# A change to a kernel

A Trainium2 kernel in raw Bass for eight cores. Each change is traced through the code before it is run; then its result is given, and at the end why.

## The inputs

From the reference program:

~~~python
D_MODEL = 1024
BATCH = 1
SEQ = 1024
DEPTH = 2
N_MIXERS = 4
HEAD_DIM = 64
N_HEADS = D_MODEL // HEAD_DIM
D_FF = 4 * D_MODEL
Q_BLOCK = 128
ROPE_THETA = 500000.0
ROT_DIM = HEAD_DIM // 4
RMS_EPS = 1e-6
NEG_INF = -1e30
FORCE_SCORE = 1e9
POOL_WINDOWS = (2, 4, 8, 16)
POOL_GROUP = D_MODEL // len(POOL_WINDOWS)
CONV_WIDTH = 3
NSA_KV_HEADS = 4
NSA_GROUP = N_HEADS // NSA_KV_HEADS
CMP_BLOCK = 32
CMP_STRIDE = 16
SLC_BLOCK = 64
SLC_TOPK = 16
WIN = 512
CMP_HIDDEN = 256
kernel_name = "hybrid_fox_pool_conv_nsa_trunk"
~~~

The reference program's inputs, by name, type and shape, before any split over the cores:

~~~text
x: float32 [1, 1024, 1024]
positions: int32 [1024]
l0_norm_mix: float32 [1024]
l0_fox_w_qkv: float32 [1024, 3072]
l0_fox_w_f: float32 [1024, 16]
l0_fox_b_f: float32 [16]
l0_fox_w_o: float32 [1024, 1024]
l0_norm_mlp: float32 [1024]
l0_mlp_w1: float32 [1024, 4096]
l0_mlp_w2: float32 [4096, 1024]
l1_norm_mix: float32 [1024]
l1_pool_w: float32 [4, 256, 256]
l1_pool_scale: float32 [1024]
l1_norm_mlp: float32 [1024]
l1_mlp_w1: float32 [1024, 4096]
l1_mlp_w2: float32 [4096, 1024]
l2_norm_mix: float32 [1024]
l2_conv_w_in: float32 [1024, 3072]
l2_conv_w: float32 [3, 1024]
l2_conv_w_out: float32 [1024, 1024]
l2_norm_mlp: float32 [1024]
l2_mlp_w1: float32 [1024, 4096]
l2_mlp_w2: float32 [4096, 1024]
l3_norm_mix: float32 [1024]
l3_nsa_w_in: float32 [1024, 2608]
l3_nsa_cmp_pe_k: float32 [32, 64]
l3_nsa_cmp_w1_k: float32 [2048, 256]
l3_nsa_cmp_w2_k: float32 [256, 64]
l3_nsa_cmp_pe_v: float32 [32, 64]
l3_nsa_cmp_w1_v: float32 [2048, 256]
l3_nsa_cmp_w2_v: float32 [256, 64]
l3_nsa_w_o: float32 [1024, 1024]
l3_norm_mlp: float32 [1024]
l3_mlp_w1: float32 [1024, 4096]
l3_mlp_w2: float32 [4096, 1024]
final_norm: float32 [1024]
~~~

## The kernel

This version passes the check below. Parts that the changes do not touch are left out, as marked.

~~~python
from contextlib import ExitStack
import numpy as np
import concourse.bass as bass
from concourse import mybir
F32 = mybir.dt.float32
F32R = mybir.dt.float32r
ACT = mybir.ActivationFunctionType
ALU = mybir.AluOpType
CORES = 8
T = 1024
D = 1024
P = 128
KD = D // P
HEADS = 16
HD = 64
PAIRS = HEADS // 2
FF = 4096
NF = FF // P
WINDOWS = (2, 4, 8, 16)
HALO = max(WINDOWS)
OWN = T // CORES
QN = OWN + HALO
Q2 = 2 * QN
# ... lines 24 to 31 stand in the diff
SCALE = HD ** -0.5
EPS = 1e-6
# ... lines 34 to 40 stand in the diff
STAT_AT = 14
O_EARLY = 2
O_AHEAD = 5
O_LAST = 4
GROUP = HALF // P
STACK = (slice(0, HALO), slice(32, 32 + HALO), slice(64, 64 + HALO))
# ... lines 47 to 55 left out
FIRST_LIMIT = 8
FIRST_AHEAD = 2
UP1_AHEAD = 15
TAIL_AHEAD = 8
def unit_order():
# ... lines 61 to 69 stand in the diff
        order += [("dn0", j, part) for part in range(NF // KD)]
        if j == POOL_AT:
            order.append(("pool", 0))
    order.append(("pool", 1))
    order += [("up1", c, kk) for kk in range(KPAIRS) for c in range(FIRST_GROUPS)]
    for c in range(FIRST_GROUPS, GROUPS):
        order += [("up1", c, kk) for kk in range(KPAIRS)]
        if c > FIRST_GROUPS:
            order += [("dn1", (c - FIRST_GROUPS - 1) * GROUP + i) for i in range(GROUP)]
    order += [("dn1", f) for f in range((GROUPS - FIRST_GROUPS - 1) * GROUP, NF)]
    return order
UNITS = unit_order()
U = {name: n for n, name in enumerate(UNITS)}
FIRST_B = U["o", 0]
UP1_ORDER = [name for name in UNITS if name[0] == "up1"]
def build(nc, weights, w_vg, x_t, x_own, b_f, gains, pool_scale, key_cols, mask, tri_in, ident_in, band_in, band_halo_in,
          gain_out, out):
    ctx = ExitStack()
    with ctx:
        def sem(name):
            return ctx.enter_context(nc.semaphore(name))
        base = (nc.sbuf_base + 31) // 32 * 32
        ctx.enter_context(nc.sbuf_tensor("arena", [P, ARENA // 4], F32))
        def at(name, shape, dt, off):
            return nc.alloc_sbuf_tensor_at(name, shape, dt, offset=base + off)
# ... lines 95 to 107 left out
        xr = at("residual", [P, KD * QN], F32, 7 * KB)
        sq_r = at("residual_squares", [P, KD * QN], F32, 7 * KB + 4608)
        GT = NT * HEADS
        tri, gate_z, gate_l, gate_a, gate_e = (at(n, [P, GT], F32, 7 * KB + 512 * i) for i, n in enumerate(
            ("lower_triangle", "gate_z", "gate_l", "gate_a", "gate_earlier")))
        keys_sb = at("key_cols", [P, 2 * NT], F32, 7 * KB + 2560)
        bf_sb = at("b_f", [P, HEADS], F32, 7 * KB + 2624)
# ... lines 115 to 121 stand in the diff
        RA = 112 * KB
        LP = 144 * KB
        x_stage = [at(f"x_stage{k}", [P, T], F32, LP + 4 * KB * k) for k in range(KD)]
        vg_raw = at("w_vg_raw", [P, KD * VG], F32, RA)
# ... lines 126 to 132 stand in the diff
        q_sb = [at(f"queries{i}", [P, QN], F32, HT + 576 * i) for i in range(2)]
        SC = HT + 4608
        sum_tmp = at("sum_tmp", [P, NT * Q2 // 2], F32, SC)
        max_all = at("max_all", [P, Q2], F32, SC + 4608)
        rstd_row = at("rstd_row", [P, QN], F32, SC + 5760)
# ... lines 138 to 141 left out
        idle_in = at("idle_operand", [P, HALF], F32, SC + 1024)
# ... lines 143 to 154 left out
        y_nat = at("y_nat", [P, D], F32, HT + 4 * KB)
        S2 = 198 * KB
# ... lines 157 to 159 left out
        z_stack = [at(f"pool_z_halo_parts{g}", [STACKED, 2 * P], F32R, off) for g, off in enumerate(
            (S2 + 1152, S2 + 3200, S2 + 6400, 1536))]
        y_sq = at("y_squares", [P, HALF], F32, S2)
        st_row = at("rstd_own_row", [P, QN], F32, S2 + 5760)
        st_ms = at("own_mean_square", [P, QN], F32, 1536)
# ... lines 165 to 180 stand in the diff
        ident_s, mask_s, gains_s, bf_s, tri_s = (sem(n) for n in ("ident_in", "mask_in", "gains_in", "bf_in", "tri_in"))
        keys_s, pscale_s, band_s, band_halo_s, xr_s, gout_s = (sem(n) for n in (
            "keys_in", "pscale_in", "band_in", "band_halo_in", "residual_in", "gain_row_in"))
        x_in = [sem(f"x_in{i}") for i in range(len(X_PIECES))]
        vg_in = [sem(f"w_vg_in{i}") for i in range(KD)]
        vg_hi_done, vg_lo_done = sem("w_vg_hi"), sem("w_vg_lo")
        w_in_a = [sem(f"w_in_a{i}") for i in range(RING_A)]
        w_in_b = [sem(f"w_in_b{i}") for i in range(RING_B)]
        w_hi, w_lo, dn0_used, up1_used, dn1_used = (sem(n) for n in ("w_hi", "w_lo", "dn0_used", "up1_used", "dn1_used"))
        consts_ready, e_zeroed, masked = sem("consts_ready"), sem("e_zeroed"), sem("masked")
        xg_hi, xg_lo, sq_done, sq_added = sem("xg_hi"), sem("xg_lo"), sem("sq_done"), sem("sq_added")
        stat_full, ms_done, rt_done, newton, rstd_done = (sem(n) for n in ("stat_full", "ms_done", "rt_done", "newton",
                                                                            "rstd_done"))
        diag_done, row_full, row_done = sem("diag_done"), sem("row_full"), sem("row_done")
        gate_step, gate_act = sem("gate_step"), sem("gate_act")
        col_full, ncol_done = sem("col_full"), sem("ncol_done")
        proj_full = sem("proj_full")
        v_done = sem("v_done")
        scale_done, k_done = sem("scale_done"), sem("k_done")
        q_half_done, q_step = sem("q_half_done"), sem("q_step")
        s_full, s_used, idle_ready = sem("s_full"), sem("s_used"), sem("idle_ready")
        max_step, max_done, sub_done, exp_done = sem("max_step"), sem("max_done"), sem("sub_done"), sem("exp_done")
        sum_step, sum_full, inv_done = sem("sum_step"), sem("sum_full"), sem("inv_done")
        pv_full, o_done, o_hi_done, o_lo_done = sem("pv_full"), sem("o_done"), sem("o_hi_done"), sem("o_lo_done")
        o_full, dn0_full, z_full = sem("o_full"), sem("dn0_full"), sem("z_full")
        x1_step, x2_step, x3_done = sem("x1_step"), sem("x2_step"), sem("x3_done")
        h_hi, h_lo, g_hi, g_lo, m_hi, m_lo = (sem(n) for n in ("h_hi", "h_lo", "g_hi", "g_lo", "m_hi", "m_lo"))
        sq1_step, sq2_done, sq2_added, sq3_done = (sem(n) for n in ("sq1_step", "sq2_done", "sq2_added", "sq3_done"))
        o_stat, dn0_stat, pool_stat = sem("o_stat"), sem("dn0_stat"), sem("pool_stat")
        inv1_step, inv3_step = sem("inv1_step"), sem("inv3_step")
        up_full, up_half, up_sum, up_relu, up_sq, hid_hi, hid_lo = (sem(n) for n in (
            "up_full", "up_half", "up_sum", "up_relu", "up_sq", "hid_hi", "hid_lo"))
        stacks_zeroed = sem("stacks_zeroed")
        z_hi_done, z_lo_done, z_twice_done, band_hi_done, band_lo_done, pooled = (sem(n) for n in (
            "z_hi_done", "z_lo_done", "z_twice_done", "band_hi_done", "band_lo_done", "pooled"))
        nat_full, nat_done = sem("nat_full"), sem("nat_done")
        relu1, sq1, turned, hid1_hi, hid1_lo = (sem(n) for n in ("relu1", "relu1_squared", "turned", "hid1_hi", "hid1_lo"))
        dn_full, y_sum, ss_done, fin_step, fin_rt = (sem(n) for n in ("dn_full", "y_sum", "ss_done", "fin_step", "fin_rt"))
        y_gain, y_done = sem("y_gain"), [sem(f"y_done{i}") for i in range(2)]
        y_out = [sem(f"y_out{i}") for i in range(2)]
        block = ctx.enter_context(nc.Block())
# ... lines 222 to 234 stand in the diff
                proj_banks.append(K1_BANK)
            elif name[0] == "v":
                proj_banks.append(LATER_V_BANKS[name[2]])
            else:
                proj_banks.append(9 - next(b for b in reversed(proj_banks) if b in (4, 5)))
        def proj_bank(n):
            return proj_banks[n]
        PV_BANKS, SUM_BANKS = [6] * (PAIRS - 1) + [4], [6] * (PAIRS - 1) + [5]
        def score_psum(t, half):
            return bank(t // 2 % 2 * 2 + half)[:, t % 2 * QN:(t % 2 + 1) * QN]
# ... lines 245 to 253 left out
        SS = VG + 16
        def xr_cols(j, first=0):
# ... lines 256 to 261 left out
        def used(u):
            name = UNITS[u]
            what = name[0]
            if what in "vkq":
                last = {"v": ("v", name[1], NT - 1), "k": ("k", name[1], 1), "q": name}[what]
                return proj_full, PROJ[last] + 1
            if what == "o":
                return o_full, name[1] + 1
            if what == "up0":
                return up_full, name[1] // 2 + 1
            if what == "dn0":
                parts = NF // KD - 1
                return (dn0_used, parts * name[1] + name[2] + 1) if name[2] < parts else (dn0_full, name[1] + 1)
            if what == "pool":
                return z_full, 2 * name[1] + 2
            if what == "up1":
                return up1_used, UP1_ORDER.index(name) + 1
            return dn1_used, name[1] + 1
        def split_limits():
# ... lines 281 to 291 left out
            limits["up1", FIRST_GROUPS - 1] = limits["first"] + FIRST_AHEAD
            for c in range(FIRST_GROUPS, GROUPS):
                limits["up1", c] = U["up1", c, KPAIRS - 1] + 1 + UP1_AHEAD
            limits["up1", GROUPS - 1] = U["dn1", (GROUPS - FIRST_GROUPS - 1) * GROUP] + TAIL_AHEAD
            for c in range(GROUPS - FIRST_GROUPS, GROUPS):
                limits["tail", c] = limits["up1", GROUPS - 1] + GROUP * (c - GROUPS + FIRST_GROUPS + 1)
            limits["tail", GROUPS - 1] = len(UNITS)
            return limits
        LIMIT = split_limits()
        @block.sync
# ... lines 302 to 321 stand in the diff
                        sp.wait_ge(proj_full, len(proj))
                    elif b < RING_B:
                        sp.wait_ge(pv_full, PAIRS)
                    else:
                        sp.wait_ge(*used(u - RING_B))
                    s = w_in_b[b % RING_B]
                sp.dma_start(slot_of(u)[0][:, :], weights[u]).then_inc(s, 16)
            for n, (k, c0, c1) in enumerate(X_PIECES):
                sp.dma_start(x_stage[k][:, c0:c1], x_t[k][:, c0:c1]).then_inc(x_in[n], 16)
                if k:
                    c = slice(k * VG, (k + 1) * VG)
                    sp.dma_start(vg_raw[:, c], w_vg[k]).then_inc(vg_in[k], 16)
            load_unit(0)
            sp.dma_start(ident[:, :], ident_in).then_inc(ident_s, 16)
            sp.dma_start(mask_sb[:, :], mask).then_inc(mask_s, 16)
            sp.dma_start(bf_sb[:, :], b_f.to_broadcast([P, HEADS])).then_inc(bf_s, 16)
            sp.dma_start(keys_sb[:, :], key_cols).then_inc(keys_s, 16)
            sp.dma_start(tri[:, :], tri_in).then_inc(tri_s, 16)
            sp.dma_start(pscale_sb[:, :], pool_scale).then_inc(pscale_s, 16)
            sp.dma_start(band[:, :], band_in).then_inc(band_s, 16)
            sp.dma_start(band_halo[:, :], band_halo_in).then_inc(band_halo_s, 16)
            for u in range(1, RING_A):
                load_unit(u)
            for u in range(RING_A, len(UNITS)):
                load_unit(u)
                if u == RING_A + 1:
                    sp.wait_ge(ncol_done, 1)
                    sp.dma_start(xr[:, :], x_own).then_inc(xr_s, 16)
                if u == U["up1", FIRST_GROUPS, 0]:
                    sp.wait_ge(dn0_full, KD)
                    sp.dma_start(gain_row[:, :], gain_out.to_broadcast([P, D])).then_inc(gout_s, 16)
            for i in range(2):
                sp.wait_ge(y_done[i], 1)
                sp.dma_start(out[:, i * HALF:(i + 1) * HALF], y_nat[:, i * HALF:(i + 1) * HALF]).then_inc(y_out[i], 16)
            for i in range(2):
                sp.wait_ge(y_out[i], 16)
        @block.gpsimd
        def _(gp):
            gp.memset(ones[:, :], 1.0).then_inc(consts_ready, 1)
            gp.memset(idle_in[:, :], 1.0).then_inc(idle_ready, 1)
            gp.memset(gate_e[:, 0:HEADS], 0.0).then_inc(e_zeroed, 1)
            for p in range(PAIRS):
                gp.wait_ge(max_step, 3 * p + 3)
                gp.partition_all_reduce(max_all[:, :], max_tmp[p % 2][:, 0:Q2], P, bass.bass_isa.ReduceOp.max).then_inc(max_done, 1)
# ... lines 366 to 380 left out
                else:
                    gp.wait_ge(sq2_added, j - 1)
                gp.wait_ge(sq2_done, j + 1)
                gp.tensor_tensor(sq_r[:, 0:QN], sq_r[:, 0:QN], sq_r[:, j * QN:(j + 1) * QN], ALU.add).then_inc(sq2_added, 1)
            gp.wait_ge(dn0_full, KD)
# ... lines 386 to 392 stand in the diff
        @block.scalar
        def _(act):
            split_at = [0]
            def split_until(n):
                for u in range(split_at[0], min(n, len(UNITS))):
                    raw, _, hi = slot_of(u)
                    split_wait(act, u)
                    act.activation(hi[:, :], raw[:, :], ACT.Copy).then_inc(w_hi, 1)
                    split_at[0] = u + 1
            def root(i, n, ms, rt):
                act.wait_ge(ms_done, i + 1)
                act.activation(rt[:, 0:n], ms[:, 0:n], ACT.Sqrt).then_inc(rt_done, 1)
            def v_part(q, t):
                n = PROJ["v", q, t]
# ... lines 407 to 415 stand in the diff
                act.wait_ge(proj_full, n + 1)
                act.activation(k_sb[:, c * HALF:(c + 1) * HALF], bank(proj_bank(n)), ACT.Copy).then_inc(k_done, 1)
            def q_halves(p):
                n = PROJ["q", p]
# ... lines 420 to 422 left out
                act.activation(q_half[:, :], ps[:, proj_bank(n) * HALF + QN:proj_bank(n) * HALF + Q2], ACT.Copy).then_inc(q_half_done, 1)
            act.dma_start(gain_sb[:, :], gains).then_inc(gains_s, 16)
            act.dma_start(vg_raw[:, 0:VG], w_vg[0]).then_inc(vg_in[0], 16)
# ... lines 426 to 428 left out
            for n, (k, c0, c1) in enumerate(X_PIECES):
                act.wait_ge(x_in[n], 16)
                act.activation(xg[:, k * T + c0:k * T + c1], x_stage[k][:, c0:c1], ACT.Copy, scale=gain_sb[:, k:k + 1]).then_inc(xg_hi, 1)
                if n == 0 or k:
                    c = slice(k * VG, (k + 1) * VG)
                    act.wait_ge(vg_in[k], 16)
                    act.activation(vg_hi[:, c], vg_raw[:, c], ACT.Copy).then_inc(vg_hi_done, 1)
# ... lines 436 to 446 left out
            act.activation(gate_l[:, :], gate_z[:, :], ACT.Abs).then_inc(gate_act, 1)
# ... lines 448 to 452 left out
            act.activation(rstd_row[:, :], bank(6)[:, 2 * P - QN:2 * P], ACT.Copy).then_inc(row_done, 1)
# ... lines 454 to 464 left out
            def attn_out(pair):
                act.wait_ge(o_done, pair + 1)
                act.activation(o_t[:, pair * Q2:pair * Q2 + QN], o_f32[:, :], ACT.Copy).then_inc(o_hi_done, 1)
            def probs(p, h):
                act.wait_ge(sub_done, 2 * p + h + 1)
                c = slice(h * NT * Q2 // 2, (h + 1) * NT * Q2 // 2)
                act.activation(logit[p % 2][:, c], logit[p % 2][:, c], ACT.Exp).then_inc(exp_done, 1)
# ... lines 472 to 496 left out
            k_part(2, 1)
            for p in range(2, PAIRS):
                act.wait_ge(pv_full, p - 1)
                for t in range(NT):
# ... lines 501 to 527 stand in the diff
                    attn_out(p)
            for j in range(KD):
                split_until(LIMIT["o", j])
                act.wait_ge(x1_step, 2 * j + 2)
                act.activation(h_t[:, j * Q2:j * Q2 + QN], xr[:, xr_cols(j)], ACT.Copy, scale=gain_sb[:, KD + j:KD + j + 1]).then_inc(h_hi, 1)
            def hid_part(i):
                act.wait_ge(up_sq, i + 1)
                act.activation(tokens3(hid, Q2, 2 * i, 2 * i + 2, 0, QN), act_sb[i % 3][:, :].rearrange("p (b n) -> p b n", n=QN),
                               ACT.Copy).then_inc(hid_hi, 1)
            act.activation(fin[:, 6:7], ones[:, 0:1], ACT.Sqrt).then_inc(consts_ready, 1)
            for i in range(NF // 2):
# ... lines 539 to 542 left out
                act.activation(half_sb[i % 2][:, :].rearrange("p (b n) -> p b n", n=QN), up_banks(i)[1], ACT.Copy).then_inc(up_half, 1)
# ... lines 544 to 552 left out
            def z_part(g):
# ... lines 554 to 556 left out
                act.activation(z_stack[g][STACK[0], :], halo, ACT.Copy).then_inc(z_hi_done, 1)
                act.activation(z_hi[:, g * 2 * P:(g + 1) * 2 * P], own, ACT.Copy).then_inc(z_hi_done, 1)
                act.wait_ge(z_hi_done, 2 * g + 1)
                act.activation(z_stack[g][STACK[2], :], z_stack[g][STACK[0], :].bitcast(F32), ACT.Copy).then_inc(z_twice_done, 1)
# ... lines 561 to 575 left out
            for c in BAND_HALVES:
                act.activation(band_hi[:, c], band[:, c], ACT.Copy, scale=pool_rstd[:, 0:1]).then_inc(band_hi_done, 1)
                if c.start == 0:
                    act.wait_ge(stacks_zeroed, len(WINDOWS) + 1)
                    for r in STACK[0:2]:
                        act.activation(band_stack[r, :], band_halo[:, :], ACT.Copy, scale=pool_rstd[0:HALO, 1:2]).then_inc(band_hi_done, 1)
# ... lines 582 to 616 left out
            for b in range(2):
                act.wait_ge(y_sum, b + 1)
                act.activation(y_sq[:, :], y_nat[:, b * HALF:(b + 1) * HALF], ACT.Square, accum_out=fin[:, b:b + 1]).then_inc(ss_done, 1)
# ... lines 620 to 625 left out
            act.activation(y_nat[:, 0:HALF], y_nat[:, 0:HALF], ACT.Copy, scale=fin[:, 6:7]).then_inc(y_done[0], 1)
        @block.vector
        def _(dve):
            split_at = [0]
            def split_until(n):
                for u in range(split_at[0], min(n, len(UNITS))):
                    raw, lo, hi = slot_of(u)
                    dve.wait_ge(w_hi, u + 1)
                    dve.tensor_tensor(lo[:, :], raw[:, :], hi[:, :].bitcast(F32), ALU.subtract).then_inc(w_lo, 1)
                    split_at[0] = u + 1
            def rstd(i, full, src, n, ms, rt, r0, nw, dst):
                dve.wait_ge(*full)
                dve.tensor_scalar(ms[:, 0:n], src, 1.0 / D, EPS, ALU.mult, ALU.add).then_inc(ms_done, 1)
# ... lines 639 to 647 left out
                dve.tensor_tensor(dst, r0[:, 0:n], nw[:, 0:n], ALU.mult).then_inc(rstd_done, 1)
            def q_scaled(p):
                dve.wait_ge(q_half_done, p + 1)
                dve.tensor_tensor(q_sb[p % 2][:, :], bank(proj_bank(PROJ["q", p]), QN), q_half[:, :], ALU.add).then_inc(q_step, 1)
                dve.wait_ge(q_step, 2 * p + 1)
                if p == 0:
                    dve.wait_ge(row_done, 1)
# ... lines 655 to 671 left out
            split_until(1)
            rstd(0, (stat_full, 1), bank(V0_ORDER[0])[:, SS:SS + NT], NT, *(tok_stat[:, i * NT:(i + 1) * NT] for i in range(4)),
                 rstd_col[:, :])
            g3 = lambda a: a[:, :].rearrange("p (t h) -> p t h", h=HEADS)
# ... lines 676 to 682 stand in the diff
            gate_rows(4, 8)
            dve.wait_ge(proj_full, NT)
            gate_rows(0, 4)
            dve.wait_ge(gate_step, 2)
            dve.wait_ge(bf_s, 16)
            dve.tensor_tensor(g3(gate_z), g3(gate_z), bf_sb[:, :].unsqueeze(1).broadcast_to([P, NT, HEADS]),
# ... lines 689 to 696 left out
            dve.scalar_tensor_tensor(g3(gate_a), g3(gate_z), 0.0, valid, ALU.min, ALU.mult).then_inc(gate_step, 1)
            dve.wait_ge(gate_act, 3)
            dve.tensor_tensor(g3(gate_l), g3(gate_l), valid, ALU.mult).then_inc(gate_step, 1)
# ... lines 700 to 704 left out
            for t in range(NT - 1):
                c = slice(t * HEADS, (t + 1) * HEADS)
                dve.wait_ge(gate_step, 6 + t)
                dve.tensor_tensor(gate_e[:, c.stop:c.stop + HEADS], gate_e[:, c], gate_a[:, c], ALU.add).then_inc(gate_step, 1)
            split_until(4)
            dve.wait_ge(col_full, 1)
            dve.tensor_tensor(g3(ncol), penalty, bank(COL_BANK, GT).rearrange("p (t h) -> p t h", h=HEADS), ALU.subtract).then_inc(ncol_done, 1)
# ... lines 712 to 714 left out
            def attn_out(p):
                dve.wait_ge(inv_done, p + 1)
                dve.wait_ge(pv_full, p + 1)
# ... lines 718 to 724 left out
            def maximum(p):
# ... lines 726 to 733 left out
                for step in range(3):
# ... lines 735 to 738 left out
                    dve.tensor_tensor(max_tmp[p % 2][:, 0:n], a[:, 0:n], a[:, n:2 * n], ALU.max).then_inc(max_step, 1)
# ... lines 740 to 770 left out
            for p in range(2, PAIRS):
                maximum(p)
                if p < PAIRS - 1:
                    attn_part(p - 2)
                    inverse_sums(p - 1)
# ... lines 776 to 786 stand in the diff
                    shifted(p, 0)
                    shifted(p, 1)
                    sums(p)
                    split_until(FIRST_B + 3)
# ... lines 791 to 793 left out
                    split_until(FIRST_B + 4)
# ... lines 795 to 797 left out
            for j in range(KD):
                x = xr[:, xr_cols(j)]
                dve.wait_ge(o_full, j + 1)
                for half in range(2):
                    if half:
                        dve.wait_ge(x1_step, 2 * j + 1)
                    dve.tensor_tensor(x, bank(O_BANKS[j])[:, half * QN:(half + 1) * QN], x, ALU.add).then_inc(x1_step, 1)
                split_until(LIMIT["o", j])
                dve.wait_ge(h_hi, j + 1)
                dve.scalar_tensor_tensor(h_t[:, j * Q2 + QN:(j + 1) * Q2], x, gain_sb[:, KD + j:KD + j + 1],
                                         h_t[:, j * Q2:j * Q2 + QN].bitcast(F32), ALU.mult, ALU.subtract).then_inc(h_lo, 1)
            def hid_part(i):
                dve.wait_ge(hid_hi, i + 1)
                dve.tensor_tensor(tokens3(hid, Q2, 2 * i, 2 * i + 2, QN, Q2), act_sb[i % 3][:, :].rearrange("p (b n) -> p b n", n=QN),
                                  tokens3(hid, Q2, 2 * i, 2 * i + 2, 0, QN).bitcast(F32), ALU.subtract).then_inc(hid_lo, 1)
            for i in range(NF // 2):
# ... lines 814 to 822 left out
                if i == STAT_AT // 2 + 2:
                    dve.wait_ge(o_stat, 1)
                    dve.tensor_scalar(st_ms[:, :], bank(O_STAT_BANK, QN), 1.0 / D, EPS, ALU.mult, ALU.add).then_inc(inv1_step, 1)
# ... lines 826 to 886 left out
            dve.tensor_scalar(fin[:, 4:5], bank(POOL_STAT_BANK, 1), 1.0 / D, EPS, ALU.mult, ALU.add).then_inc(inv3_step, 1)
# ... lines 888 to 909 left out
            dve.tensor_scalar(ms, ms, 1.0 / D, EPS, ALU.mult, ALU.add).then_inc(fin_step, 1)
# ... lines 911 to 922 left out
        def _(pe):
            xg_hi_t = lambda k, c0, n: xg[:, k * T + c0:k * T + c0 + n]
            xg_lo_t = lambda k, c0, n: xg[:, (KD + k) * T + c0:(KD + k) * T + c0 + n]
            def bank_free(n):
                if proj_bank(n) < 4:
                    pe.wait_ge(s_used, 2 * NT * (V_PAIR[proj[n][1]] + 1) - 4 * (proj_bank(n) < 2))
                    return
                name = proj[max(m for m in range(n) if proj_bank(m) == proj_bank(n))]
                pe.wait_ge(*{"v": lambda: (v_done, NT * name[1] + (V0_ORDER.index(name[2]) if name[1] == 0 else name[2]) + 1),
                             "k": lambda: (k_done, 2 * name[1] + name[2] + 1),
# ... lines 933 to 949 stand in the diff
                for k in range(KD):
                    value_step(q, t, k)
            def key_step(p, c, k):
                n = PROJ["k", p, c]
                u = U["k", p]
                _, lo, hi = slot_of(u)
                if k == 0:
                    bank_free(n)
                    if c == 0:
                        pe.wait_ge(w_lo, u + 1)
# ... lines 960 to 962 left out
                mm = pe.matmul(bank(proj_bank(n)), lo[:, w], xg_hi_t(k, c * HALF, HALF), start=False, stop=(k == KD - 1))
                if k == KD - 1:
                    mm.then_inc(proj_full, 1)
# ... lines 966 to 968 left out
            def queries(p):
# ... lines 970 to 972 left out
                _, lo, hi = slot_of(u)
                pe.wait_ge(w_lo, u + 1)
                both = xg[:, :].rearrange("p (h k t) -> p h k t", h=2, k=KD)
                for k in range(KD):
# ... lines 977 to 981 left out
                    pe.matmul(bank(proj_bank(n), QN), lo[:, w], xg_hi_t(k, FIRST_Q, QN), start=False, stop=False)
                    if k:
                        mm = wide()
                mm.then_inc(proj_full, 1)
            def sums(p):
                pe.wait_ge(sum_step, 3 * p + 3)
# ... lines 988 to 994 stand in the diff
                mm.then_inc(sum_full, 1)
            def scores(p):
                pe.wait_ge(q_step, 2 * p + 2)
                if p == 0:
                    pe.wait_ge(ncol_done, 1)
                for c in range(2):
                    pe.wait_ge(k_done, 2 * p + c + 1)
                    for b in (2 * c, 2 * c + 1):
# ... lines 1003 to 1010 stand in the diff
                                mm = pe.matmul(score_psum(t, half), k_sb[r, t * P:(t + 1) * P], q_sb[p % 2][r, :], start=True, stop=True)
                        mm.then_inc(s_full, 1)
                    if p < PAIRS - 1:
                        for k in range(4 * c, 4 * c + 4):
# ... lines 1015 to 1034 stand in the diff
                wide = lambda: pe.matmul(dst[:, 0:Q2], hi[:, w], src[:, k * Q2:(k + 1) * Q2], start=first, stop=last)
                if first:
                    wide()
                mm = pe.matmul(dst[:, 0:QN], lo[:, w], src[:, k * Q2:k * Q2 + QN], start=False, stop=False)
                return mm if first else wide()
            def idle(b, n, src):
                for _ in range(n):
# ... lines 1042 to 1063 left out
            for k in range(1, KD):
# ... lines 1065 to 1067 left out
                for t in V0_ORDER:
                    pe.matmul(bank(t, VG), xg_hi_t(k, t * P, P), vg_hi[:, c], start=False, stop=False)
                    pe.matmul(bank(t, VG), xg_lo_t(k, t * P, P), vg_hi[:, c], start=False, stop=False)
                    mm = pe.matmul(bank(t, VG), xg_hi_t(k, t * P, P), vg_lo[:, c], start=False, stop=(k == KD - 1))
                    if k == KD - 1:
                        mm.then_inc(proj_full, 1)
                        if t == V0_ORDER[STAT_BEHIND]:
                            pe.wait_ge(sq_added, KD - 1)
                            for n in range(NT):
                                mm = pe.matmul(bank(V0_ORDER[0])[:, SS + n:SS + n + 1], sq_sum[:, n * P:(n + 1) * P], ones[:, 0:1],
                                               start=True, stop=True)
                            mm.then_inc(stat_full, 1)
            keys(0, 0)
            pe.wait_ge(diag_done, 1)
            pe.wait_ge(v_done, V0_ORDER.index(6) + 1)
# ... lines 1083 to 1085 left out
            pe.wait_ge(v_done, NT)
# ... lines 1087 to 1090 left out
            for p in range(PAIRS):
                scores(p)
                if p < PAIRS - 1:
                    if p:
                        sums(p - 1)
                    queries(p + 1)
# ... lines 1097 to 1109 stand in the diff
            pe.wait_ge(s_used, 2 * NT * PAIRS)
            def attn_product(j, k):
                u = U["o", j]
                _, lo, hi = slot_of(u)
                if k == 0:
                    pe.wait_ge(w_lo, u + 1)
                if j == 0 or k == PAIRS - 1:
                    pe.wait_ge(o_lo_done, k + 1)
                mm = token_step(bank(O_BANKS[j]), slice(k * P, (k + 1) * P), lo, hi, o_t, k, k == 0, k == PAIRS - 1)
                if k == PAIRS - 1:
                    mm.then_inc(o_full, 1)
# ... lines 1121 to 1128 left out
            def up(f, k):
                i, half = divmod(f, 2)
                u = U["up0", f]
                _, lo, hi = slot_of(u)
                if k == 0:
                    pe.wait_ge(w_lo, u + 1)
# ... lines 1135 to 1138 left out
                mm = token_step(bank(2 * (i % 3) + half), slice(k * P, (k + 1) * P), lo, hi, h_t, k, k == 0, k == KD - 1)
                if half and k == KD - 1:
                    mm.then_inc(up_full, 1)
# ... lines 1142 to 1150 left out
            def pool_product(g):
                u = U["pool", g // 2]
                _, lo, hi = slot_of(u)
                pe.wait_ge(w_lo, u + 1)
                pe.wait_ge(g_lo, 2 * g + 2)
                pe.wait_ge(up_sum, NF // 2)
                for out_z, first, last in zip(z_psum(g), (HALO, 0), (QN, HALO)):
                    for kt in range(2):
# ... lines 1159 to 1163 left out
                        mm = pe.matmul(out_z, x_hi, lo[:, c], start=False, stop=(kt == 1))
                mm.then_inc(z_full, 1)
# ... lines 1166 to 1182 left out
            for j in range(KD):
                if j >= 2:
                    pe.wait_ge(x2_step, 3 * (j - 2) + 1)
                for part in range(NF // KD):
                    u = U["dn0", j, part]
                    _, lo, hi = slot_of(u)
                    pe.wait_ge(w_lo, u + 1)
                    for kk in range(KD):
# ... lines 1191 to 1193 left out
                        mm = token_step(bank(DN0_BANKS[j % 2]), slice(kk * P, (kk + 1) * P), lo, hi, hid, k, k == 0, k == NF - 1)
# ... lines 1195 to 1198 left out
            def stat(first, last, start):
                for i, c in enumerate((HALO, 0)):
                    mm = pe.matmul(bank(DN0_STAT_BANKS[i], 1), sq_r[:, first + c:first + c + P], ones[:, 0:1], start=start, stop=last)
# ... lines 1202 to 1210 left out
            def up_group(c, k):
                u = U["up1", c, k // 2]
                _, lo, hi = slot_of(u)
# ... lines 1214 to 1221 left out
                mm = pe.matmul(bank(c % 4), x_hi, lo[:, w], start=False, stop=(k == KD - 1))
                if k % 2:
                    mm.then_inc(up1_used, 1)
            def turn(c):
# ... lines 1226 to 1232 left out
                for i in range(GROUP):
                    mm = pe.transpose(bank(4 + c % 2)[:, i * P:(i + 1) * P], hid_nat[c % 3][:, i * P:(i + 1) * P], ident[:, :])
                mm.then_inc(turned, 1)
            def down(c):
                last = c == GROUPS - 1
                for n, (i, b) in enumerate([(i, b) for b in range(2) for i in range(GROUP)] if last else
# ... lines 1239 to 1241 left out
                    _, lo, hi = slot_of(u)
# ... lines 1243 to 1250 left out
                    mm = pe.matmul(bank(6 + b), h_hi_t, lo[:, cols], start=False, stop=(f == NF - 1))
                    if f == NF - 1:
                        mm.then_inc(dn_full, 1)
                    elif b and not last:
                        mm.then_inc(dn1_used, 1)
# ... lines 1256 to 1271 left out
            for j in range(KD):
                mm = pe.transpose(bank(4 + j // 4)[:, j % 4 * P:(j % 4 + 1) * P], xr[:, xr_cols(j, HALO)], ident[:, :])
                if j % 4 == 3:
                    mm.then_inc(nat_full, 1)
            for c in range(FIRST_GROUPS, GROUPS):
                for k in range(KD):
                    up_group(c, k)
                if c == FIRST_GROUPS:
                    pe.wait_ge(nat_done, 2)
                    pe.wait_ge(sq3_done, KD)
                    for k in range(KD):
                        mm = pe.matmul(bank(POOL_STAT_BANK, 1), sq_r[:, k * OWN:(k + 1) * OWN], ones[:, 0:1], start=(k == 0),
                                       stop=(k == KD - 1))
                    mm.then_inc(pool_stat, 1)
# ... lines 1286 to 1292 left out
def host_constants(core):
    first = (CORES - 1 - core) * OWN
# ... lines 1295 to 1299 left out
    token = np.arange(OWN) + core * OWN
    s, t = np.arange(-HALO, OWN)[:, None], np.arange(OWN)[None, :]
    band = np.stack([np.where((s <= t) & (s > t - w), 1.0 / np.minimum(token + 1, w), 0) - (s == t) for w in WINDOWS], 1)
    band = (band * there[FIRST_Q:, None, None]).astype(np.float32)
    return {"mask": np.ascontiguousarray(mask, np.float32), "key_cols": key_cols,
            "band": np.ascontiguousarray(band[HALO:].reshape(OWN, -1)),
            "band_halo": np.ascontiguousarray(band[:HALO, :, :HALO].reshape(HALO, -1)),
            "tri": np.triu(np.ones((P, P), np.float32)), "ident": np.eye(P, dtype=np.float32)}
def weight_units(w_qkv, w_o, w1_0, w2_0, w_pool, w1_1, w2_1):
# ... lines 1309 to 1315 stand in the diff
        "up0": lambda f: tiles(w1_0, f * P, P),
        "dn0": lambda j, part: tiles(w2_0[part * D:(part + 1) * D], j * P, P),
        "pool": lambda i: tiles(w_pool[2 * i:2 * i + 2].reshape(4 * P, 2 * P), 0, 2 * P),
        "up1": lambda c, kk: tiles(w1_1[kk * 2 * P:(kk + 1) * 2 * P], c * HALF, HALF),
        "dn1": lambda f: w2_1[f * P:(f + 1) * P],
    }
    return np.stack([cut[name[0]](*name[1:]) for name in UNITS])
def kernel(**inputs):
    import concourse.bacc as _bacc
    from concourse.bass_utils import run_bass_kernel_spmd as _run
    v = {name: np.asarray(a) for name, a in inputs.items()}
    columns = lambda a: np.ascontiguousarray(a.reshape(-1, P).T)
# ... lines 1328 to 1334 stand in the diff
        "pool_scale": columns(v["l1_pool_scale"]),
        "gain_out": np.ascontiguousarray(v["final_norm"].reshape(1, D)),
    }
    cores = []
    for core in range(CORES):
        n = (core + 1) * OWN
        x = np.zeros((T, D), np.float32)
# ... lines 1342 to 1356 left out
~~~

## The check

Each version is built for the chip and then run in the instruction-level simulator with its race detector on. The run must end, and the outputs must be finite and agree with the reference within bounds. A version can fail by a data race, a semaphore race, a deadlock, NaN or inf, wrong values, a read of memory that it has not written, or a refusal by the build. The simulator fills memory that was never written with NaN and refuses most reads of bytes that still belong to an earlier tile.

## Change 1, to the kernel above

~~~diff
--- before.py
+++ after.py
@@ -24,8 +24,10 @@
 FIRST_Q = T - QN
 NT = T // P
 HALF = 512
-VQ = 256
-VG = VQ + HEADS
+V_WIDTHS = (384, 384, 256)
+V_FIRST = (0, 3, 6)
+V_BEHIND = 2
+VG = V_WIDTHS[0] + HEADS
 V0_ORDER = (4, 5, 6, 7, 0, 1, 2, 3)
 X_PIECES = [(0, HALF, HALF + 2 * P), (0, HALF + 2 * P, T), (0, 0, HALF)] + [(k, 0, T) for k in range(1, KD)]
 FIRST_PIECES = len(X_PIECES) - KD + 1
@@ -34,7 +36,7 @@
 NEG = -1e30
 KB = 1024
 ARENA = 206 * KB
-RING_A, RING_B = 4, 16
+RING_A, RING_B = 5, 16
 SQ_BUFS = 3
 STAT_BEHIND = 0
 SPLIT_AHEAD = 14
@@ -61,9 +63,9 @@
     order = [("k", 0), ("q", 0)]
     for p in range(PAIRS - 1):
         order += [("q", p + 1), ("k", p + 1)]
-        if p in (2, 4):
-            order += [("v", p // 2, 0), ("v", p // 2, 1)]
-    order += [("v", 3, 0), ("v", 3, 1)]
+        if p == V_BEHIND:
+            order += [("v", 1, i) for i in range(3)]
+    order += [("v", 2, 0), ("v", 2, 1)]
     order += [("o", j) for j in range(KD)]
     order += [("up0", f) for f in range(NF)]
     for j in range(KD):
@@ -115,7 +117,7 @@
         XG = 16 * KB
         xg = at("x_gain_parts", [P, 2 * KD * T], F32R, XG)
         VK = 80 * KB
-        v_sb = at("values", [P, NT * VQ], F32, VK)
+        v_sb = [at(f"values{g}", [P, NT * n], F32, VK + off) for g, (n, off) in enumerate(zip(V_WIDTHS, (0, 20 * KB, 0)))]
         k_sb = at("keys", [P, T], F32, VK + 16 * KB)
         sq_x = [at(f"x_squares{i}", [P, T], F32, VK + 16 * KB + 4 * KB * i) for i in range(SQ_BUFS)]
         sq_sum = at("x_squares_sum", [P, T], F32, VK + 28 * KB)
@@ -126,7 +128,7 @@
         vg_lo = at("w_vg_lo", [P, KD * VG], F32R, RA)
         vg_hi = at("w_vg_hi", [P, KD * VG], F32R, RA + 4 * KD * VG)
         logit = [at(f"logit{i}", [P, NT * Q2], F32, LP + 9216 * i) for i in range(2)]
-        max_tmp = [at(f"max_tmp{i}", [P, NT * Q2 // 2], F32, LP + 18432 + 9216 * i) for i in range(2)]
+        max_tmp = [at(f"max_tmp{i}", [P, NT * Q2 // 2], F32, LP + 18432 + 4608 * i) for i in range(2)]
         OT = 180 * KB
         o_t = at("attn_out_parts", [P, PAIRS * Q2], F32R, OT)
         HT = 189 * KB
@@ -165,16 +167,21 @@
         def ring_slot(n, off):
             return (at(f"w_raw{n}", [P, 1024], F32, off), at(f"w_lo{n}", [P, 1024], F32R, off),
                     at(f"w_hi{n}", [P, 1024], F32R, off + 4 * KB))
-        ring_a = [ring_slot(f"a{i}", RA + 8 * KB * i) for i in range(RING_A)]
-        a_places = [RA + 8 * KB * ((FIRST_B + i + RING_A - 1) % RING_A) for i in range(RING_A)]
+        A_PLACES = [RA + 8 * KB * i for i in range(4)] + [LP + 27648]
+        ring_a = [ring_slot(f"a{i}", off) for i, off in enumerate(A_PLACES)]
+        wide_a = at("w_three", [P, 3 * 2048], F32R, RA)
+        def place_a(u):
+            return (u + 2) % RING_A
+        a_left = [u for u in range(FIRST_B - RING_A, FIRST_B) if place_a(u) < 4]
+        a_places = [A_PLACES[place_a(u)] for u in a_left]
         b_places = a_places[0:2] + [VK + 24 * KB, VK + 16 * KB] + a_places[2:4] + [XG + 8 * KB * i for i in range(8)]
         b_places += [VK, VK + 8 * KB]
         ring_b = [ring_slot(f"b{i}", off) for i, off in enumerate(b_places)]
-        slot_q0 = ring_slot("q0", LP + 18432)
+        slot_first = [ring_slot("k0", OT), ring_slot("q0", LP + 18432)]
         def slot_of(u):
-            if u == 1:
-                return slot_q0
-            return ring_a[(u + RING_A - 1) % RING_A] if u < FIRST_B else ring_b[(u - FIRST_B) % RING_B]
+            if u < 2:
+                return slot_first[u]
+            return ring_a[place_a(u)] if u < FIRST_B else ring_b[(u - FIRST_B) % RING_B]
         ps = ctx.enter_context(nc.psum_tensor("acc", [P, 8 * HALF], F32))
         def bank(b, n=HALF):
             return ps[:, b * HALF:b * HALF + n]
@@ -222,13 +229,13 @@
         proj = [("v", 0, t) for t in V0_ORDER] + [("k", 0, 0), ("q", 0), ("k", 0, 1)]
         for p in range(PAIRS - 1):
             proj += [("k", p + 1, 0), ("q", p + 1), ("k", p + 1, 1)]
-            if p in (2, 4):
-                proj += [("v", p // 2, t) for t in range(NT)]
-        proj += [("v", 3, t) for t in range(NT)]
+            if p == V_BEHIND:
+                proj += [("v", 1, t) for t in range(NT)]
+        proj += [("v", 2, t) for t in range(NT)]
         PROJ = {name: n for n, name in enumerate(proj)}
         K1_BANK, COL_BANK = 7, 3
         LATER_V_BANKS = (4, 5, 0, 1, 2, 3, 4, 5)
-        V_PAIR = {1: 2, 2: 4, 3: PAIRS - 1}
+        V_PAIR = {1: V_BEHIND, 2: PAIRS - 1}
         proj_banks = list(V0_ORDER)
         for name in proj[NT:]:
             if name[0] == "k" and name[2]:
@@ -302,20 +309,20 @@
         def _(sp):
             def load_unit(u):
                 if u < FIRST_B:
-                    if u >= RING_A:
+                    if u >= RING_A + 2:
                         sp.wait_ge(*used(u - RING_A))
                     elif u == 1:
                         sp.wait_ge(sq_done, KD - 1)
                         sp.wait_ge(xg_lo, FIRST_PIECES + KD - 2)
                     elif u:
                         sp.wait_ge(proj_full, NT)
-                    s = w_in_a[(u + RING_A - 1) % RING_A]
+                    s = w_in_a[place_a(u)]
                 else:
                     b = u - FIRST_B
                     if b < 2:
-                        sp.wait_ge(*used(u - RING_A))
+                        sp.wait_ge(*used(a_left[b]))
                     elif b == 2:
-                        sp.wait_ge(row_done, 1)
+                        sp.wait_ge(pv_full, V_FIRST[2])
                     elif b == 3:
                         sp.wait_ge(s_full, NT // 2 * PAIRS)
                     elif b < RING_B - 2:
@@ -386,7 +393,7 @@
             gp.memset(band_stack[:, :].bitcast(F32), 0.0).then_inc(stacks_zeroed, 1)
         def split_wait(eng, u):
             if u < FIRST_B:
-                eng.wait_ge(w_in_a[(u + RING_A - 1) % RING_A], 16 * (u // RING_A + 1))
+                eng.wait_ge(w_in_a[place_a(u)], 16 * (u // RING_A + 1))
             else:
                 b = u - FIRST_B
                 eng.wait_ge(w_in_b[b % RING_B], 16 * (b // RING_B + 1))
@@ -407,9 +414,10 @@
                 act.wait_ge(proj_full, n + 1)
                 if q == 0:
                     act.wait_ge(gate_step, 1 if t >= 4 else 2)
-                elif t == 0:
-                    act.wait_ge(pv_full, 2 * q)
-                act.activation(v_sb[:, t * VQ:(t + 1) * VQ], bank(proj_bank(n), VQ), ACT.Copy,
+                elif q == 2 and t == 0:
+                    act.wait_ge(pv_full, V_FIRST[1])
+                w = V_WIDTHS[q]
+                act.activation(v_sb[q][:, t * w:(t + 1) * w], bank(proj_bank(n), w), ACT.Copy,
                                scale=rstd_col[:, t:t + 1]).then_inc(v_done, 1)
             def k_part(p, c):
                 n = PROJ["k", p, c]
@@ -501,27 +509,27 @@
                     logits(p, t)
                 if p < PAIRS - 1:
                     attn_out(p - 2)
-                    split_until(U["k", p + 1] + 3)
+                    split_until(U["k", p + 1] + (4 if p == V_BEHIND else 3))
                     k_part(p + 1, 0)
                     q_halves(p + 1)
                     probs(p, 0)
                     probs(p, 1)
                     k_part(p + 1, 1)
-                    if p in (2, 4):
+                    if p == V_BEHIND:
                         for t in range(NT):
-                            v_part(p // 2, t)
+                            v_part(1, t)
                             if t == 3:
-                                split_until(U["v", p // 2, 1] + 3)
+                                split_until(U["v", 1, 2] + 3)
                 else:
                     attn_out(p - 2)
                     for t in range(3):
-                        v_part(3, t)
+                        v_part(2, t)
                     probs(p, 0)
                     probs(p, 1)
                     for t in range(3, 5):
-                        v_part(3, t)
+                        v_part(2, t)
                     for t in range(5, NT):
-                        v_part(3, t)
+                        v_part(2, t)
                     split_until(FIRST_B + 3)
                     attn_out(p - 1)
                     split_until(FIRST_B + 5)
@@ -676,7 +684,7 @@
             per_tile = lambda a: a.unsqueeze(2).broadcast_to([P, NT, HEADS])
             valid, penalty = per_tile(keys_sb[:, 0:NT]), per_tile(keys_sb[:, NT:2 * NT])
             def gate_rows(t0, t1):
-                dve.tensor_tensor(g3(gate_z)[:, t0:t1], ps[:, :].rearrange("p (t n) -> p t n", n=HALF)[:, t0:t1, VQ:VG],
+                dve.tensor_tensor(g3(gate_z)[:, t0:t1], ps[:, :].rearrange("p (t n) -> p t n", n=HALF)[:, t0:t1, V_WIDTHS[0]:VG],
                                   rstd_col[:, t0:t1].unsqueeze(2).broadcast_to([P, t1 - t0, HEADS]), ALU.mult).then_inc(gate_step, 1)
             dve.wait_ge(rstd_done, 1)
             dve.wait_ge(proj_full, 4)
@@ -776,11 +784,11 @@
                     q_scaled(p + 1)
                     shifted(p, 0)
                     shifted(p, 1)
-                    split_until(U["k", p + 1] + 3)
+                    split_until(U["k", p + 1] + (4 if p == V_BEHIND else 3))
                     sums(p)
                     attn_out(p - 1)
-                    if p in (2, 4):
-                        split_until(U["v", p // 2, 1] + 3)
+                    if p == V_BEHIND:
+                        split_until(U["v", 1, 2] + 3)
                 else:
                     attn_part(p - 2)
                     inverse_sums(p - 1)
@@ -933,17 +941,24 @@
                              "q": lambda: (q_step, 2 * name[1] + 1)}[name[0]]())
             def value_step(q, t, k):
                 n = PROJ["v", q, t]
-                dst = bank(proj_bank(n), VQ)
-                u = U["v", q, k // 4]
-                _, lo, hi = slot_of(u)
-                c = slice(k % 4 * VQ, (k % 4 + 1) * VQ)
+                dst = bank(proj_bank(n), V_WIDTHS[q])
                 if k == 0:
                     bank_free(n)
-                if t == 0 and k % 4 == 0:
-                    pe.wait_ge(w_lo, u + 1)
-                pe.matmul(dst, xg_hi_t(k, t * P, P), hi[:, c], start=(k == 0), stop=False)
-                pe.matmul(dst, xg_lo_t(k, t * P, P), hi[:, c], start=False, stop=False)
-                mm = pe.matmul(dst, xg_hi_t(k, t * P, P), lo[:, c], start=False, stop=(k == KD - 1))
+                if q == 1:
+                    dst = dst.rearrange("p (s n) -> p s n", s=3)
+                    slots = wide_a[:, :].rearrange("p (s n) -> p s n", s=3)
+                    lo, hi = slots[:, :, k * P:(k + 1) * P], slots[:, :, 1024 + k * P:1024 + (k + 1) * P]
+                    if t == 0 and k == 0:
+                        pe.wait_ge(w_lo, U["v", 1, 2] + 1)
+                else:
+                    u = U["v", 2, k // 4]
+                    c = slice(k % 4 * V_WIDTHS[2], (k % 4 + 1) * V_WIDTHS[2])
+                    lo, hi = (w[:, c] for w in slot_of(u)[1:])
+                    if t == 0 and k % 4 == 0:
+                        pe.wait_ge(w_lo, u + 1)
+                pe.matmul(dst, xg_hi_t(k, t * P, P), hi, start=(k == 0), stop=False)
+                pe.matmul(dst, xg_lo_t(k, t * P, P), hi, start=False, stop=False)
+                mm = pe.matmul(dst, xg_hi_t(k, t * P, P), lo, start=False, stop=(k == KD - 1))
                 if k == KD - 1:
                     mm.then_inc(proj_full, 1)
             def values(q, t):
@@ -988,7 +1003,7 @@
                 if SUM_BANKS[p] in PV_BANKS[:p]:
                     pe.wait_ge(o_done, p)
                 if p == PAIRS - 1:
-                    pe.wait_ge(v_done, NT * (PAIRS // 2))
+                    pe.wait_ge(v_done, NT * len(V_WIDTHS))
                 for half in range(2):
                     mm = pe.matmul(sum_psum(p)[half * HD:(half + 1) * HD, :], ones[:, 0:HD], sum_tmp[:, half * QN:(half + 1) * QN],
                                    start=True, stop=True)
@@ -1003,8 +1018,8 @@
                         done = NT // 2 * p + b
                         if done >= 2:
                             pe.wait_ge(s_used, 4 * (done - 1))
-                        if p in (3, 5) and b < 2:
-                            pe.wait_ge(v_done, NT * (p // 2) + LATER_V_BANKS.index(2 * b + 1) + 1)
+                        if p == V_BEHIND + 1 and b < 2:
+                            pe.wait_ge(v_done, NT + LATER_V_BANKS.index(2 * b + 1) + 1)
                         for t in (2 * b, 2 * b + 1):
                             for half in range(2):
                                 r = slice(half * HD, (half + 1) * HD)
@@ -1015,20 +1030,21 @@
                             key_step(p + 1, 0, k)
                     else:
                         for k in range(KD):
-                            value_step(3, c, k)
+                            value_step(2, c, k)
             def weighted_values(p):
                 if PV_BANKS[p] in PV_BANKS[:p]:
                     pe.wait_ge(o_done, p)
                 if PV_BANKS[p] == SUM_BANKS[p]:
                     pe.wait_ge(inv_done, p + 1)
                 out_v = bank(PV_BANKS[p], QN)
+                g = max(i for i, first in enumerate(V_FIRST) if first <= p)
                 for t in range(NT):
-                    pe.wait_ge(v_done, NT * (p // 2) + t + 1 if p > 1 else NT)
+                    pe.wait_ge(v_done, NT * g + t + 1 if g else NT)
                     if t % 4 == 0:
                         pe.wait_ge(exp_done, 2 * p + t // 4 + 1)
                     for half in range(2):
-                        c, q = t * VQ + p % 2 * P + half * HD, t * Q2 + half * QN
-                        mm = pe.matmul(out_v[half * HD:(half + 1) * HD, :], v_sb[:, c:c + HD], logit[p % 2][:, q:q + QN],
+                        c, q = t * V_WIDTHS[g] + (p - V_FIRST[g]) * P + half * HD, t * Q2 + half * QN
+                        mm = pe.matmul(out_v[half * HD:(half + 1) * HD, :], v_sb[g][:, c:c + HD], logit[p % 2][:, q:q + QN],
                                        start=(t == 0), stop=(t == NT - 1))
                 mm.then_inc(pv_full, 1)
             def token_step(dst, w, lo, hi, src, k, first, last):
@@ -1097,13 +1113,13 @@
                     keys(p + 1, 1)
                     if p:
                         weighted_values(p - 1)
-                    if p in (2, 4):
+                    if p == V_BEHIND:
                         for t in range(NT):
-                            values(p // 2, t)
+                            values(1, t)
                 else:
                     sums(p - 1)
                     for t in range(2, NT):
-                        values(3, t)
+                        values(2, t)
                     weighted_values(p - 1)
                     sums(p)
                     weighted_values(p)
@@ -1309,7 +1325,8 @@
     def tiles(w, c0, n):
         return w.reshape(-1, P, w.shape[1])[:, :, c0:c0 + n].transpose(1, 0, 2).reshape(P, -1)
     cut = {
-        "v": lambda q, half: tiles(w_qkv[half * HALF:(half + 1) * HALF], 2 * D + q * VQ, VQ),
+        "v": lambda g, i: (tiles(w_qkv, 2 * D + V_FIRST[1] * P + i * P, P) if g == 1 else
+                           tiles(w_qkv[i * HALF:(i + 1) * HALF], 2 * D + V_FIRST[2] * P, V_WIDTHS[2])),
         "k": lambda p: tiles(w_qkv, D + p * P, P),
         "q": lambda p: tiles(w_qkv, p * P, P),
         "o": lambda j: tiles(w_o, j * P, P),
@@ -1328,7 +1345,7 @@
     shared = {
         "weights": weight_units(v["l0_fox_w_qkv"], v["l0_fox_w_o"], v["l0_mlp_w1"], v["l0_mlp_w2"], v["l1_pool_w"],
                                 v["l1_mlp_w1"], v["l1_mlp_w2"]),
-        "w_vg": np.ascontiguousarray(np.concatenate([v["l0_fox_w_qkv"][:, 2 * D:2 * D + VQ], v["l0_fox_w_f"]], 1)
+        "w_vg": np.ascontiguousarray(np.concatenate([v["l0_fox_w_qkv"][:, 2 * D:2 * D + V_WIDTHS[0]], v["l0_fox_w_f"]], 1)
                                      .reshape(KD, P, VG)),
         "b_f": np.ascontiguousarray(v["l0_fox_b_f"].reshape(1, HEADS)),
         "gains": np.concatenate([columns(v[n]) for n in ("l0_norm_mix", "l0_norm_mlp", "l1_norm_mix", "l1_norm_mlp")], 1),
~~~

### Trace

**Step 1: the diff in order.**
- Constants: value groups of 384, 384 and 256 columns, VG = 400, RING_A = 5.
- Unit order: `("v",1,0..2)` after p = 2, `("v",2,0..1)` at the end.
- `v_sb` becomes three tensors at VK, VK+20 KB and VK. `max_tmp` pitch goes from 9216 to 4608.
- Ring A: places 0-3 at RA, place 4 at LP+27648. `wide_a` views places 0-2. `a_left` and `a_places` are rebuilt. k0 moves to OT, q0 stays at LP+18432.
- `proj` and `V_PAIR` follow the new groups.
- `load_unit` changes its wait threshold, its semaphore index, and the b = 0, 1, 2 waits. `split_wait` changes its index.
- ACT and DVE change split limits and v parts. PE changes `value_step`, `sums`, `scores`, `weighted_values` and the pair loop. The host packing follows.

**Step 2: indices.** Order: k0=0, q0=1, q1=2, k1=3, q2=4, k2=5, q3=6, k3=7, v1=8,9,10, q4=11, k4=12, q5=13, k5=14, q6=15, k6=16, q7=17, k7=18, v2=19,20. FIRST_B = 21. `place_a(u)=(u+2)%5` gives 0→2, 1→3, 2→4, 3→0, 4→1, 5→2, 6→3, 7→4, 8→0, 9→1, 10→2, 20→2. The v1 units sit in places 0, 1, 2, as `wide_a` (24 KB at RA, stride 2048 floats, hi at +1024) needs.

**Step 3: early space.** vg_lo is 8·400·4 = 12800 bytes and vg_hi ends at RA+25600. That reaches place 3 (RA+24576), which is why k0 leaves the ring. k0 takes 180-188 KB inside `o_t` (9216 bytes from 180 KB). `o_t` is first written after `o_done`, which follows `pv_full` 1, and PE issues those matmuls after the k0 keys. Place 4 is LP+27648 to LP+35840, that is 171-179 KB, below OT. `max_tmp` is 4608 bytes each, ending at LP+27648, so they just touch. Tensors in the omitted allocation lines cannot be checked.

**Step 4: is place 4 free of `x_stage` 6 and 7 when u = 2 loads?** u = 2 waits `proj_full, NT`. After the first stopped tile PE waits `sq_added, KD-1`, so `proj_full` 8 implies both the xg parts and the squares. Closed. Places 0-3 held vg data, which the same wait releases.

**Step 5: value buffers.** `v_sb[0]` is VK+0..12 KB. `v_sb[1]` is VK+20..32 KB, clear of `k_sb` (VK+16..20) and above squares that were consumed long before. `v_sb[2]` is 8 KB over `v_sb[0]`, guarded by `act.wait_ge(pv_full, V_FIRST[1])` = 3, so pairs 0-2 are done. Ring B's b = 2 (VK+24 KB) waits `pv_full` 6, so pairs 3-5 are done. b = 3 (VK+16 KB) follows it on SP and also waits for all 32 score increments. These order the reads.

**Step 6: ring B on ring A.** `a_left` = [16, 18, 19, 20], places 3, 0, 1, 2. b0 waits used(16) (k6) and b1 waits used(18) (k7). The last two, on the v2 slots, come under `proj_full, len(proj)`. Correct.

**Step 7: PE arithmetic.** The v1 destination [P,3,128] is 384 contiguous columns in one bank. The moving operand is [P,3,128] at stride 2048. Slot s holds columns 2D+384+128s, and k·128 picks the K tile, matching `tiles(w_qkv, ..., P)`. PE waits w_lo ≥ 11 for all three. v2 uses 4 K tiles of 256 per unit. VG plus statistics reaches column 424 of 512. In `weighted_values`, p = 5 gives g = 1 and offset 256 of 384; p = 7 gives g = 2, offset 128.

**Step 8: PSUM reuse.** `scores(3)` b = 0 uses banks 0 and 1. Bank 1 is index 3, so v_done ≥ 12. b = 1 uses banks 2 and 3, so v_done ≥ 14. `sums(7)` waits 24 = 3·8. For k4,0 in bank 4 the last user is v1 t = 6, so v_done 15. All reachable.

**Step 9: deadlock?** At p = 2 ACT splits up to unit 10. Load 10 waits used(5)=k2, finished in pair 1's PE work. At t = 3 it splits 11 and 12, whose loads wait used(6)=q3 and used(7)=k3, both issued before `values(1, t)`. At p = 3 units 13 and 14 wait used(8) and used(9), all of v1, already issued. At p = 6, unit 20 waits used(15)=q6, done. b2's `pv_full` 6 comes at PE p = 6, before the p = 7 split to FIRST_B+3. No cycle shows.

**Step 10: semaphore counts of ring A.** The wait is `16 * (u // RING_A + 1)`. Place 2 serves u = 0, 5, 10, 15, 20 with targets 16, 32, 48, 64, 80. Place 3 serves u = 1, 6, 11, 16 with 16, 32, 48, 64. The totals are right.

**Step 11: can increments of two loads on one of these semaphores mix?** For u ≥ 7, `used(u - RING_A)` proves that the previous load on that semaphore was waited for, split and consumed. The threshold is `if u >= RING_A + 2`, however, so u = 5 and u = 6 take `elif u: sp.wait_ge(proj_full, NT)`. That protects bytes, since k0 and q0 live outside the ring, but `w_in_a[2]` is shared by u = 0 and 5 and `w_in_a[3]` by u = 1 and 6.

Run SP: u = 1 starts after `sq_done` 7 and `xg_lo` 9. Then come `proj_full` ≥ 8 and DMAs 2, 3, 4, 5, 6 with nothing else between; the `ncol_done` wait follows load 6. Nothing here waits for DMA 1 to land or for ACT to pass `wait_ge(w_in_a[3], 16)`.

`proj_full` 8 comes from the v0 matmuls, which need xg parts, vg parts and `sq_added`, but neither w_lo nor unit 1. PE's first use of q0 comes later. DVE's `split_until(1)` covers unit 0 only, and unit 1 falls under a later call. The exact ACT split line is omitted, but no printed edge runs from its wait for unit 1 to SP.

**Step 12: does same-queue issue close it?** The Trainium skill's page on DMA bandwidth and descriptors says a DMA's 16 increments come from engines that finish independently, completion is not FIFO per issuing engine, and two in-flight DMAs sharing a semaphore can satisfy a wait before the first has landed. So `>= 16` for q0 can be met by a mix of increments from loads 1 and 6. Under the old ring of four, u = 4 and u = 5 waited used(0) and used(1), which separated the pairs. The increase of the threshold to 7 removes exactly that separation.

**Step 13: weighing.** Bank reuse and progress hold on the printed lines. An open fault is the shared `w_in_a[3]` for q0 and q3, and likewise `w_in_a[2]` for k0 and k2. It arises early, before attention, and values would probably still be right on a usual schedule, so the detector would be what reports it. The forecast is a semaphore race; the remaining chance of a pass rests on the detector treating one queue's completions as ordered, or on an omitted edge.

Verdict before the run: it fails with a semaphore race (chance of passing: 23 in 100).

### Result

The version failed with a semaphore race.

~~~text
SemaphoreRace: SP (I-246) increments semaphore 133:w_in_a2 from 16 to 32 and is not ordered after Activation (I-676)'s wait for it >= 16, which can be met by SP (I-227) (incremented it to 16) and also by this update: on hardware the wait may pass after either.
~~~

## Why change 1 failed

Another version passed the same check. Against the failing version:

~~~diff
--- before.py
+++ after.py
@@ -168,8 +168,9 @@
             return (at(f"w_raw{n}", [P, 1024], F32, off), at(f"w_lo{n}", [P, 1024], F32R, off),
                     at(f"w_hi{n}", [P, 1024], F32R, off + 4 * KB))
         A_PLACES = [RA + 8 * KB * i for i in range(4)] + [LP + 27648]
-        ring_a = [ring_slot(f"a{i}", off) for i, off in enumerate(A_PLACES)]
-        wide_a = at("w_three", [P, 3 * 2048], F32R, RA)
+        parts_a = at("w_parts_a", [P, 4 * 2048], F32R, RA)
+        ring_a = [(at(f"w_rawa{i}", [P, 1024], F32, off), parts_a[:, 2048 * i:2048 * i + 1024],
+                   parts_a[:, 2048 * i + 1024:2048 * (i + 1)]) for i, off in enumerate(A_PLACES[0:4])] + [ring_slot("a4", A_PLACES[4])]
         def place_a(u):
             return (u + 2) % RING_A
         a_left = [u for u in range(FIRST_B - RING_A, FIRST_B) if place_a(u) < 4]
@@ -191,6 +192,7 @@
         x_in = [sem(f"x_in{i}") for i in range(len(X_PIECES))]
         vg_in = [sem(f"w_vg_in{i}") for i in range(KD)]
         vg_hi_done, vg_lo_done = sem("w_vg_hi"), sem("w_vg_lo")
+        w_in_first = [sem(f"w_in_first{i}") for i in range(2)]
         w_in_a = [sem(f"w_in_a{i}") for i in range(RING_A)]
         w_in_b = [sem(f"w_in_b{i}") for i in range(RING_B)]
         w_hi, w_lo, dn0_used, up1_used, dn1_used = (sem(n) for n in ("w_hi", "w_lo", "dn0_used", "up1_used", "dn1_used"))
@@ -316,7 +318,7 @@
                         sp.wait_ge(xg_lo, FIRST_PIECES + KD - 2)
                     elif u:
                         sp.wait_ge(proj_full, NT)
-                    s = w_in_a[place_a(u)]
+                    s = w_in_first[u] if u < 2 else w_in_a[place_a(u)]
                 else:
                     b = u - FIRST_B
                     if b < 2:
@@ -392,8 +394,10 @@
             gp.wait_ge(dn0_full, KD)
             gp.memset(band_stack[:, :].bitcast(F32), 0.0).then_inc(stacks_zeroed, 1)
         def split_wait(eng, u):
-            if u < FIRST_B:
-                eng.wait_ge(w_in_a[place_a(u)], 16 * (u // RING_A + 1))
+            if u < 2:
+                eng.wait_ge(w_in_first[u], 16)
+            elif u < FIRST_B:
+                eng.wait_ge(w_in_a[place_a(u)], 16 * len(range(2, u + 1)[::-RING_A]))
             else:
                 b = u - FIRST_B
                 eng.wait_ge(w_in_b[b % RING_B], 16 * (b // RING_B + 1))
@@ -946,7 +950,7 @@
                     bank_free(n)
                 if q == 1:
                     dst = dst.rearrange("p (s n) -> p s n", s=3)
-                    slots = wide_a[:, :].rearrange("p (s n) -> p s n", s=3)
+                    slots = parts_a[:, 0:3 * 2048].rearrange("p (s n) -> p s n", s=3)
                     lo, hi = slots[:, :, k * P:(k + 1) * P], slots[:, :, 1024 + k * P:1024 + (k + 1) * P]
                     if t == 0 and k == 0:
                         pe.wait_ge(w_lo, U["v", 1, 2] + 1)
~~~

The message names `w_in_a2`, which serves units 0 (k0) and 5 (k2), since `place_a(u)` is `(u + 2) % RING_A` and gives 2 for both.

Change 1 altered `if u >= RING_A:` to `if u >= RING_A + 2:`. Load 5 therefore waits only for `proj_full, NT`, not for `used(0)`, which is `proj_full` 11. The eight v0 tiles give `proj_full` 8 without using unit 0's weights. SP can thus raise the semaphore from 16 to 32 while Activation's `>= 16` wait for unit 0 may still be pending. I-227 is load 0 and I-246 is load 5, by the values. Moving k0 to `OT` separated the bytes but not the count.

The repair gives units 0 and 1 their own `w_in_first[u]`. Ring counts then start at unit 2: `len(range(2, u + 1)[::-RING_A])` is 1 for unit 5 and 2 for unit 10, and load 10 waits `used(5)`. This is a cure.

The deciding rule is in the message and in the Trainium skill's page on DMA bandwidth and descriptors: with two DMAs in flight on one semaphore, the later one's engine increments can fill the earlier one's count. A chip could therefore split k0 before all its weights have landed. Not run there; a slow engine in load 0 would be needed.

The trace in hindsight. The forecast was right. Steps 11 and 12 decided it: loads 5 and 6 skip `used(u - RING_A)`, and the old ring's waits on `used(0)` and `used(1)` had kept the counts apart.

Step 11 followed `w_in_a[3]` (units 1 and 6) first and named `w_in_a[2]` (units 0 and 5), the reported one, beside it. The pair on `w_in_a[3]` has the same shape and is likely, though not reported; the passing version removes both.

Step 11 rested on Activation's omitted split line. The message settles the doubt about a hidden edge for `w_in_a2`, and step 13's doubt whether the detector takes one queue's completions as ordered. Step 13's view that values would probably be right is a guess, not run.

To carry over. When the first loads of a ring move to private buffers and so lose their reuse wait, check whether they still share a completion semaphore with the next load of that place, because a wait for 16 needs the later load ordered after it or after the increments that it counted.
